# A change to a kernel

A Trainium2 kernel in Tile. Each change is traced through the code before it is run; then its result is given, and at the end why.

## The inputs

From the reference program:

~~~python
D_MODEL = 1024
BATCH = 1
SEQ = 512
DEPTH = 2
HEAD_DIM = 64
NA_HEADS = 8
DIFF_HEADS = 4
GQA_Q_HEADS = 8
GQA_KV_HEADS = 2
BRANCH_WIDTH = 512
N_BRANCHES = 3
D_FF = 2816
GRID_W = 64
NA_WIN_ROWS = 8
NA_WIN_COLS = 16
WINDOW = 128
BLOCK = 128
T5_BUCKETS = 32
T5_MAX_DIST = 128
T5_HEADS = DIFF_HEADS + GQA_Q_HEADS
NEG_INF = -1e30
EPS = 1e-6
PROJ_SPLITS = (
    NA_HEADS * HEAD_DIM, NA_HEADS * HEAD_DIM, NA_HEADS * HEAD_DIM,
    DIFF_HEADS * 2 * HEAD_DIM, DIFF_HEADS * 2 * HEAD_DIM, DIFF_HEADS * 2 * HEAD_DIM,
    GQA_Q_HEADS * HEAD_DIM, GQA_KV_HEADS * HEAD_DIM, GQA_KV_HEADS * HEAD_DIM,
)
W_IN_COLS = sum(PROJ_SPLITS)
PROJ_OFFSETS = tuple(sum(PROJ_SPLITS[:i + 1]) for i in range(len(PROJ_SPLITS) - 1))
kernel_name = "hybrid_parallel_gated_encoder"
_drawn_inputs = setup_inputs
def setup_inputs(seed: int = 0) -> dict:
    key = jax.random.key(seed)
    ks = jax.random.split(key, 16)
    def nrm(k, shape, scale):
        return jax.random.normal(k, shape, jnp.float32) * scale
    return {
        "x": nrm(ks[0], (BATCH, SEQ, D_MODEL), 1.0),
        "w_in": nrm(ks[1], (DEPTH, D_MODEL, W_IN_COLS), D_MODEL ** -0.5),
        "w_branch": nrm(ks[2], (DEPTH, N_BRANCHES, BRANCH_WIDTH, D_MODEL), BRANCH_WIDTH ** -0.5),
        "w_gate": nrm(ks[3], (DEPTH, D_MODEL, N_BRANCHES * D_MODEL), D_MODEL ** -0.5),
        "b_gate": nrm(ks[4], (DEPTH, N_BRANCHES * D_MODEL), 0.02),
        "w_o": nrm(ks[5], (DEPTH, D_MODEL, D_MODEL), D_MODEL ** -0.5),
        "norm_g": 1.0 + nrm(ks[6], (DEPTH, 3, D_MODEL), 0.02),
        "final_g": 1.0 + nrm(ks[7], (D_MODEL,), 0.02),
        "ffn_w_gate": nrm(ks[8], (DEPTH, 2, D_MODEL, D_FF), D_MODEL ** -0.5),
        "ffn_w_up": nrm(ks[9], (DEPTH, 2, D_MODEL, D_FF), D_MODEL ** -0.5),
        "ffn_w_down": nrm(ks[10], (DEPTH, 2, D_FF, D_MODEL), D_FF ** -0.5),
        "na_rpb": nrm(ks[11], (DEPTH, NA_HEADS, 2 * NA_WIN_ROWS - 1, 2 * NA_WIN_COLS - 1), 0.1),
        "diff_lambda": nrm(ks[12], (DEPTH, 4, HEAD_DIM), 0.1),
        "diff_subln_g": 1.0 + nrm(ks[13], (DEPTH, 2 * HEAD_DIM), 0.02),
        "gqa_sink": nrm(ks[14], (DEPTH, GQA_Q_HEADS), 0.5),
        "rel_bias_table": nrm(ks[15], (T5_BUCKETS, T5_HEADS), 0.1),
    }
def setup_inputs(seed=0):
    import zlib
    import numpy as np
    out = dict(_drawn_inputs(seed))
    spreads = {}
    factors = {'b_gate': 8.0,
     'final_g': 2.855,
     'na_rpb': 6.242,
     'diff_lambda': 2.699,
     'diff_subln_g': 4.578,
     'gqa_sink': 8.0}
    for name, (base, spread) in spreads.items():
        noise = np.random.default_rng([zlib.crc32(name.encode()), seed]).standard_normal(out[name].shape)
        drawn = base * np.exp(spread * noise) if base else spread * noise
        out[name] = __import__('jax').numpy.asarray(drawn.astype(out[name].dtype))
    for name, factor in factors.items():
        out[name] = (out[name] * factor).astype(out[name].dtype)
    return out
~~~

## The kernel

This version passes the check below. Parts that the changes do not touch are left out, as marked.

~~~python
import math
from contextlib import ExitStack
import numpy as np
import concourse.bass as bass
import concourse.tile as tile
from concourse import mybir
from concourse.masks import make_identity
from concourse._compat import with_exitstack
F32 = mybir.dt.float32
F32R = mybir.dt.float32r
AF = mybir.ActivationFunctionType
ALU = mybir.AluOpType
P = 128
S = 512
D = 1024
KC = D // P
DEPTH = 2
FF = 2816
MF = FF // P
GRID = 64
ROWS = S // GRID
H = S // 2
NEG = 1e30
BIG = 3e38
# ... lines 25 to 32 stand in the diff
    const = ctx.enter_context(tc.tile_pool(name="const", bufs=1))
    xpool = ctx.enter_context(tc.tile_pool(name="xpool", bufs=1))
    wpool = ctx.enter_context(tc.tile_pool(name="wpool", bufs=4))
    work = ctx.enter_context(tc.tile_pool(name="work", bufs=4))
    small = ctx.enter_context(tc.tile_pool(name="small", bufs=6))
    dram = ctx.enter_context(tc.tile_pool(name="dram", bufs=1, space=bass.MemoryType.DRAM))
    psum = ctx.enter_context(tc.tile_pool(name="psum", bufs=1, space=bass.MemoryType.PSUM))
# ... lines 40 to 47 stand in the diff
        residual[m] = dram.tile([P, S], F32, tag=f"d_x{step}_{m}", name="d_x")
        nc.gpsimd.dma_start(residual[m], t)
    ng = const.tile([P, DEPTH * 3 * KC], F32, tag="ng", name="ng")
    nc.scalar.dma_start(ng, a["norm_g"])
# ... lines 52 to 58 left out
    def weights(src, width=1024):
        raw = wpool.tile([P, 1024], F32, tag="raw", name="raw", bufs=3)
        hi = wpool.tile([P, 1024], F32R, tag="whi", name="whi")
        lo = wpool.tile([P, 1024], F32R, tag="wlo", name="wlo")
        for c in range(0, src.shape[-1], width):
            w = slice(c, min(c + width, src.shape[-1]))
            nc.sync.dma_start(raw[:, w], src[:, w])
            nc.scalar.copy(hi[:, w], raw[:, w])
            nc.vector.tensor_tensor(out=lo[:, w], in0=raw[:, w], in1=f(hi[:, w]), op=ALU.subtract)
        return hi, lo
    def parted(src, dst=None):
        hi = wpool.tile([P, 1024], F32R, tag="whi", name="whi")
        lo = wpool.tile([P, 1024], F32R, tag="wlo", name="wlo")
        nc.scalar.copy(hi, src)
        nc.vector.tensor_tensor(out=lo, in0=src, in1=f(hi), op=ALU.subtract)
        return hi, lo
    def mm_tile():
        return psum.tile([P, S], F32, tag="mm", name="mm", bufs=3)
    def st_tile():
        return psum.tile([P, S], F32, tag="t", name="st", bufs=2)
    def product(ps, wparts, xhi, xlo):
        n = len(wparts)
        for k, (wh, wl) in enumerate(wparts):
            nc.tensor.matmul(ps, wh, xhi[k], start=k == 0, stop=False)
            nc.tensor.matmul(ps, wh, xlo[k], start=False, stop=False)
        for k, (wh, wl) in enumerate(wparts):
            nc.tensor.matmul(ps, wl, xhi[k], start=False, stop=k == n - 1)
    def cols(w, n, width=P):
        return [(w[0][:, i * width : (i + 1) * width], w[1][:, i * width : (i + 1) * width]) for i in range(n)]
    def split(src, pool, tag, bufs=None):
        hi = pool.tile([P, S], F32R, tag=tag, name=tag, bufs=bufs)
        nc.scalar.copy(hi, src)
        lo = pool.tile([P, S], F32R, tag=tag, name=tag, bufs=bufs)
        nc.vector.tensor_tensor(out=lo, in0=src, in1=f(hi), op=ALU.subtract)
        return hi, lo
    class Norm:
# ... lines 95 to 100 left out
        def parts(self, k, xk):
            g = self.gain[:, k : k + 1]
            hi = xpool.tile([P, S], F32R, tag=f"h{k}", name=f"h{k}")
            nc.scalar.activation(hi, xk, AF.Copy, scale=g)
            lo = xpool.tile([P, S], F32R, tag=f"l{k}", name=f"l{k}")
# ... lines 106 to 115 left out
        def sums(self):
# ... lines 117 to 119 left out
        def finish(self):
            pb = spread(self.rs)
            rb = work.tile([P, S], F32, tag="rb", name="rb", bufs=1)
            nc.scalar.copy(rb, pb)
            self.rb = rb
    def rstd(sq, scale, rt, rs):
        ps = st_tile()
# ... lines 127 to 139 left out
    def reversed_view(t, last, dims):
        return bass.AP(tensor=t.tensor, offset=t.offset + last, ap=[list(t.ap[0]), *[[-s, n] for s, n in dims]])
    hot = []
    tab = small.tile([32, 36], F32, tag="tab", name="tab", bufs=1)
    def table_loads(fp):
        nc.gpsimd.memset(tab, 0.0)
        hot.extend(fp.tile([32, 512], F32, tag="g", name="hot", bufs=GBUFS) for _ in range(2))
# ... lines 147 to 150 left out
    def position_tables(fp):
        for i in range(2):
            ps = st_tile()
            nc.tensor.matmul(ps[0:36, :], tab, hot[i], start=True, stop=True)
            td = fp.tile([36, 512], F32, tag="g", name="td", bufs=GBUFS)
# ... lines 156 to 159 left out
                nc.gpsimd.dma_start(d_gqa[:, 0:256], td[0:8, 256:512])
            else:
                nc.vector.memset(td[0:8, 128:256], NEG)
                nc.gpsimd.dma_start(d_gqa[:, 256:512], td[0:8, 0:256])
# ... lines 164 to 170 stand in the diff
            nc.gpsimd.dma_start(bg, a["b_gate"][l])
            sg = small.tile([P, 1], F32, tag=f"sg{l}", name="sg", bufs=1)
# ... lines 173 to 179 stand in the diff
            own.append([bg, sg, sink, lq])
    def small_values(fp):
        for l in range(DEPTH):
            bg, sg, sink, lq = own[l]
# ... lines 184 to 188 left out
            lp = fp.tile([P, 2, 64], F32, tag="g", name="lp", bufs=GBUFS)
            nc.vector.tensor_tensor(out=lp, in0=lq[:, :, 0, :], in1=lq[:, :, 1, :], op=ALU.mult)
# ... lines 191 to 193 left out
            nlam = small.tile([P, 1], F32, tag=f"nlam{l}", name="nlam", bufs=1)
            nc.vector.tensor_tensor(out=nlam, in0=ls[:, 1:2], in1=ls[:, 0:1], op=ALU.subtract)
            nc.vector.tensor_scalar_add(nlam, nlam, -lam_init)
            own[l] = bg, sg, sink, nsink, nlam
    def advance(m, ps, rb, fp, nxt):
        t = x_tile(m)
        room = quarters(fp)
        d, sq = [room[:, n : n + 2, :].rearrange("p a c -> p (a c)") for n in (0, 2)]
        nc.vector.scalar_tensor_tensor(out=d, in0=ps, scalar=0.5, in1=rb, op0=ALU.mult, op1=ALU.mult)
        nc.vector.tensor_tensor(out=t, in0=d, in1=t, op=ALU.add)
        x_keep(m, t, nxt.step)
        nxt.chunk(m, t, lambda: sq)
    def ffn(l, i, h, nxt=None):
        with tc.tile_pool(name="ffn", bufs=1) as fp:
# ... lines 208 to 214 stand in the diff
            for m in range(2 if first else 0, MF):
# ... lines 216 to 224 stand in the diff
                wu = weights(a["w_gu"][l, i, m, 1])
                pg = mm_tile()
                product(pg, cols(wg, KC), h.hi, h.lo)
                if m == 0:
                    h.sums()
                pu = mm_tile()
# ... lines 231 to 245 stand in the diff
                for c in range(0, MF, 8):
                    n = min(8, MF - c)
                    parts.append((c, n, cols(weights(a["w_down"][l, i, m, :, c * P : (c + n) * P]), n)))
                ps = mm_tile()
                for c, n, w in parts:
                    for k in range(n):
                        nc.tensor.matmul(ps, w[k][0], ghi[c + k], start=c + k == 0, stop=False)
                        nc.tensor.matmul(ps, w[k][0], glo[c + k], start=False, stop=False)
                    for k in range(n):
                        nc.tensor.matmul(ps, w[k][1], ghi[c + k], start=False, stop=c + k == MF - 1)
                advance(m, ps, h.rb, fp, nxt)
# ... lines 257 to 264 stand in the diff
        t = quarters(fp).rearrange("p a c -> p (a c)")
        gn, un = t[:, 0:S], t[:, S : 2 * S]
        nc.vector.tensor_tensor(out=gn, in0=pg, in1=h.rb, op=ALU.mult)
        nc.scalar.activation(gn, gn, AF.Silu)
        nc.vector.tensor_tensor(out=un, in0=pu, in1=gn, op=ALU.mult)
        keep(fp, un, ghi, glo)
    class Sides:
        def __init__(self, fp, h, p, xs):
            e, o = p, 4 + p
            t = []
            for k in (e, o):
                x = xs[k]
                if x is None:
                    x = x_tile(k)
# ... lines 279 to 317 stand in the diff
            wh, wl = w
            for k, (bh, bl) in enumerate(b):
                nc.tensor.matmul(ps, wh[k], bh, start=start and k == 0, stop=False, skip_group_check=True)
                nc.tensor.matmul(ps, wh[k], bl, start=False, stop=False, skip_group_check=True)
            for k, (bh, bl) in enumerate(b):
                nc.tensor.matmul(ps, wl[k], bh, start=False, stop=stop and k == 3, skip_group_check=True)
        def side(n):
            return [s.t[n - 1] for s in sides]
        pa = mm_tile().rearrange("p (a c) -> p a c", a=2)
        pr = psum.tile([P, 2, H], F32, tag="s", name="pr", bufs=2)
        pv = psum.tile([P, 2, H], F32, tag="t", name="pv", bufs=2)
# ... lines 329 to 351 stand in the diff
            (wpool.tile([P, 1024], F32R, tag="whi", name="whi"), wpool.tile([P, 1024], F32R, tag="wlo", name="wlo"))
            for _ in range(4)
        ]
        ps = [mm_tile(), mm_tile(), mm_tile(), psum.tile([P, S], F32, tag="av", name="av", bufs=1)]
        xs = [None] * KC
        raws = [wpool.tile([P, 1024], F32, tag="raw", name="raw", bufs=3) for _ in range(3)]
        raws.append(fp.tile([P, 1024], F32, tag="sum", name="raw4", bufs=2))
        def load(k, queue):
            xs[k] = fp.tile([P, S], F32, tag="g", name="xf", bufs=GBUFS)
            queue.dma_start(xs[k], a["xT"][k])
        def fetch(n, w, queue):
            queue.dma_start(raws[n][:, w], a["w_gu"][l, i, n // 2, n % 2][:, w])
        def part(n, w):
            (hi, lo), raw = ws[n], raws[n]
            nc.scalar.copy(hi[:, w], raw[:, w])
            nc.vector.tensor_tensor(out=lo[:, w], in0=raw[:, w], in1=f(hi[:, w]), op=ALU.subtract)
        pairs = [slice(k * P, (k + 2) * P) for k in range(0, KC, 2)]
        for j, w in enumerate(pairs):
# ... lines 370 to 376 left out
        for k in range(KC):
            h.parts(k, xs[k])
            if k % 2 == 0:
                for n in range(4):
                    part(n, pairs[k // 2])
            for n in range(4):
                wk = slice(k * P, (k + 1) * P)
# ... lines 384 to 390 stand in the diff
            for k in range(KC):
                wk = slice(k * P, (k + 1) * P)
                nc.tensor.matmul(ps[n], ws[n][1][:, wk], h.hi[k], start=False, stop=k == KC - 1)
            if n == 1:
                h.sums()
            if n == 2:
                h.finish()
        gated(h, fp, ps[0], ps[1], ghi, glo)
# ... lines 399 to 407 stand in the diff
        pt = psum.tile([P, 4, P], F32, tag="t", name="t", bufs=2)
        for j in range(4):
# ... lines 410 to 416 stand in the diff
        ss = small.tile([P, 8], F32, tag="ss", name="ss", bufs=1)
        rs = small.tile([P, 8], F32, tag="rsf", name="rs", bufs=1)
        hr = rs[:, 4:8]
        nc.vector.tensor_scalar_mul(hr, h.rs[:, 0:4], 0.5)
        def rows(t, e):
            return at(out, 16 * t * D + e, [[D, 16], [GRID * D, ROWS], [1, half]])
        def chunk(c, e):
            return cols(weights(a["w_last"][e, c]), 2, half)
        def add(ps, w, c, t):
            ts = slice(t * P, (t + 1) * P)
            for k, (wh, wl) in enumerate(w):
                g, n = 2 * c + k, MF - 1
                nc.tensor.matmul(ps, ghi[g][:, ts], wh, start=g == 0, stop=False)
                nc.tensor.matmul(ps, glo[g][:, ts], wh, start=False, stop=False)
                nc.tensor.matmul(ps, ghi[g][:, ts], wl, start=False, stop=g == n)
        def advanced(ps, t, e):
            x = xt[t][e]
            nc.vector.scalar_tensor_tensor(out=x, in0=ps, scalar=hr[:, t : t + 1], in1=x, op0=ALU.mult, op1=ALU.add)
# ... lines 435 to 437 left out
        n = MF // 2
        ps = [psum.tile([P, half], F32, tag=g, name=g, bufs=b) for g, b in (("mm", 3), ("mm", 3), ("mm", 3), ("av", 1))]
        for c in range(n):
# ... lines 441 to 446 stand in the diff
            nc.vector.tensor_scalar(pre[:, t : t + 1], ss[:, 2 * t : 2 * t + 1], 1.0 / D, EPS, op0=ALU.mult, op1=ALU.add)
            nc.vector.tensor_tensor(out=x, in0=x, in1=fg[:, :half], op=ALU.mult)
        ps = [psum.tile([P, half], F32, tag=g, name=g, bufs=b) for g, b in (("s", 2), ("s", 2), ("t", 2), ("t", 2))]
        for c in range(n - 4):
            w = chunk(c, 1)
            for t in range(4):
                add(ps[t], w, c, t)
        ws = [chunk(c, 1) for c in range(n - 4, n)]
        for t in range(4):
            for c, w in enumerate(ws):
                add(ps[t], w, n - 4 + c, t)
            x = advanced(ps[t], t, 1)
            r = rs[:, t : t + 1]
            nc.vector.tensor_scalar(r, ss[:, 2 * t + 1 : 2 * t + 2], 1.0 / D, pre[:, t : t + 1], op0=ALU.mult, op1=ALU.add)
            nc.gpsimd.tensor_tensor(out=r, in0=r, in1=nhalf[:, 0:1], op=ALU.pow)
            x0 = xt[t][0]
            nc.scalar.activation(x0, x0, AF.Copy, scale=r)
            nc.sync.dma_start(rows(t, 0), x0)
            nc.vector.scalar_tensor_tensor(out=x, in0=x, scalar=r, in1=fg[:, half:], op0=ALU.mult, op1=ALU.mult)
            nc.scalar.dma_start(rows(t, half), x)
    def mixer(l, h, nxt):
        with tc.tile_pool(name="mix", bufs=1) as mp:
            bg, sg, sink, nsink, nlam = own[l]
# ... lines 470 to 496 left out
            def qk(n):
# ... lines 498 to 505 left out
                yield
                k = scaled_by(pk, 1.0) if n == 0 else project(2 * n + 1, 1.0)
                ks = [stack(k, odd) for odd in range(2)]
                pairs[n] = qs, [(t, t) for t in ks]
                yield
            def v_half(src, emit):
                wa, wb = weights(src[0]), weights(src[1])
                w = cols(wa, 4, 256) + cols(wb, 4, 256)
                for t in range(4):
                    ts = slice(t * P, (t + 1) * P)
                    ps = mm_tile()[:, :256]
                    for k in range(KC):
                        nc.tensor.matmul(ps, h.hi[k][:, ts], w[k][0], start=k == 0, stop=False)
                        nc.tensor.matmul(ps, h.lo[k][:, ts], w[k][0], start=False, stop=False)
                    for k in range(KC):
                        nc.tensor.matmul(ps, h.hi[k][:, ts], w[k][1], start=False, stop=k == KC - 1)
                    emit(t, ps, h.rs[:, t : t + 1])
                    if t % 2:
# ... lines 524 to 540 stand in the diff
                        pv = ps[t][:, half * 256 : half * 256 + 256].rearrange("p (h d) -> p h d", d=64)
                        nc.scalar.activation(v[:, :, 0:64], pv, AF.Copy, scale=r)
                        nc.vector.scalar_tensor_tensor(
                            out=v[:, :, 64:P], in0=pv, scalar=r, in1=f(v[:, :, 0:64]), op0=ALU.mult, op1=ALU.subtract
                        )
                        v_na[half].append(v)
                yield
            def v_diff(half):
                blocks = []
                v_d.append(blocks)
                def emit(t, ps, r):
                    v = mp.tile([P, 2, 256], F32R, tag="v", name="vd", bufs=8)
                    nc.scalar.activation(v[:, 0, :], ps, AF.Copy, scale=r)
                    nc.vector.scalar_tensor_tensor(
                        out=v[:, 1, :], in0=ps, scalar=r, in1=f(v[:, 0, :]), op0=ALU.mult, op1=ALU.subtract
                    )
                    blocks.append(v)
                yield from v_half(a["w_v"][l, half], emit)
# ... lines 559 to 563 left out
            def l_tile():
                return mp.tile([P, S], F32, tag="lg", name="lg", bufs=5)
# ... lines 566 to 605 left out
            def attend_na(pair):
# ... lines 607 to 609 left out
                for odd in range(2):
                    head = 2 * pair + odd
                    rp = work.tile([P, 640], F32, tag="acc", name="rp", bufs=1)
                    src = a["na_rpb"]
# ... lines 614 to 621 left out
                    bias = mp.tile([P, 3, 32, ROWS], F32, tag="pb", name="nab", bufs=2)
# ... lines 623 to 630 left out
                    tot = small.tile([P, 4], F32, tag="tot", name="tot")
# ... lines 632 to 640 left out
                    for j in range(4):
# ... lines 642 to 648 left out
                        softmax(
                            p,
                            ps,
                            bias[:, (0, 1, 1, 2)[j]].rearrange("p c r -> p (c r)"),
                            BIG,
                            negm[:, j : j + 1],
                            tot[:, j : j + 1],
                        )
                        nc.vector.reciprocal(tot[:, j : j + 1], tot[:, j : j + 1])
                        nc.scalar.activation(p, p, AF.Copy, scale=tot[:, j : j + 1])
                        yield after(2, lambda j=j, p=full, turned=turned: turned(j, p))
            def attend_diff(head):
                q, k = pairs.pop(4 + head)
                v = v_d[head // 2]
# ... lines 663 to 669 stand in the diff
                    for b in range(4):
                        nc.tensor.transpose(pt[:, b, :], p[:, b * P : (b + 1) * P], ident)
                    nc.scalar.copy(ph[:, :, jj, :], pt)
                    nc.vector.tensor_tensor(out=pl[:, :, jj, :], in0=pt, in1=f(ph[:, :, jj, :]), op=ALU.subtract)
                    if jj:
                        return lambda: gather(half, ph, pl)
                def gather(half, ph, pl):
                    if half == 0:
                        held.append(av_tile())
# ... lines 679 to 681 left out
                    for b in range(4):
                        e = slice((head % 2) * P, (head % 2) * P + P)
                        hi = ph[:, b].rearrange("p a c -> p (a c)")
                        lo = pl[:, b].rearrange("p a c -> p (a c)")
                        for vp, pp in ((v[b][:, 0, e], hi), (v[b][:, 0, e], lo), (v[b][:, 1, e], hi)):
# ... lines 687 to 702 left out
                for half in range(2):
                    ph = mp.tile([P, 4, 2, P], F32R, tag="pt", name="ph", bufs=4)
                    pl = mp.tile([P, 4, 2, P], F32R, tag="pt", name="pl", bufs=4)
                    for jj in range(2):
                        j = 2 * half + jj
                        negm = small.tile([P, 4], F32, tag="negm", name="negm")
                        tot = small.tile([P, 4], F32, tag="tot", name="tot")
                        pc = []
                        for c in range(2):
                            ps = s_tile()
                            scores(ps, q[c], k[c], slice(j * P, j * P + P), slice(0, S))
                            pc.append(l_tile())
                            softmax(
                                pc[c],
                                ps,
                                bias[:, 48 - 16 * j : 112 - 16 * j].rearrange("p c r -> p (c r)"),
                                BIG,
                                negm[:, c : c + 1],
                                tot[:, c : c + 1],
                            )
# ... lines 723 to 729 stand in the diff
                        )
                        yield lambda half=half, jj=jj, p=pc[0], ph=ph, pl=pl: turn(half, jj, p, ph, pl)
            def attend_gqa(pair):
                q, kd, v = q_gqa[pair], kv_gqa[0], kv_gqa[1]
                y = mp.tile([P, S], F32, tag="y", name="y", bufs=2)
                g = pair // 2
                for odd in range(2):
                    head = 2 * pair + odd
                    bias = mp.tile([P, 384], F32, tag="pb", name="cb", bufs=2)
                    nc.sync.dma_start(bias, at(d_gqa, head * 512, [[1, P], [1, 384]]))
                    negm = small.tile([P, 4], F32, tag="negm", name="negm")
                    tot = small.tile([P, 4], F32, tag="tot", name="tot")
                    ph = mp.tile([P, 10, P], F32R, tag="pt", name="ph", bufs=4)
                    pl = mp.tile([P, 10, P], F32R, tag="pt", name="pl", bufs=4)
                    def folded(odd=odd, ph=ph, pl=pl):
                        fold(
                            y,
                            gather([b[:, g] for b in v], ph, pl),
                            odd,
                            lambda ap: ap.rearrange("p (c r) -> p r c", r=ROWS),
                            lambda ap: ap.rearrange("p (r c) -> p r c", c=GRID),
                        )
                        if odd:
                            ys[2].append(split(y, mp, "yp", 12))
                    def turned(j, p, ph=ph, pl=pl, folded=folded):
                        turn(j, p, ph, pl)
                        return folded if j == 3 else None
                    for j in range(4):
                        i0, i1 = near(j)
                        w = (i1 - i0 + 1) * P
                        u = (i0 - j + 1) * P
                        ps = s_tile()[:, :w]
                        scores(ps, (q[odd], q[odd]), kd[g], slice(j * P, j * P + P), slice(i0 * P, i0 * P + w))
                        p = l_tile()[:, :w]
                        softmax(p, ps, reversed_view(bias, 383 - u, [[1, w]]), nsink[:, head : head + 1], negm[:, j : j + 1], tot[:, j : j + 1])
                        se = small.tile([P, 1], F32, tag="se", name="se")
                        nc.scalar.activation(se, negm[:, j : j + 1], AF.Exp, bias=sink[:, head : head + 1])
                        nc.vector.tensor_tensor(out=tot[:, j : j + 1], in0=tot[:, j : j + 1], in1=se, op=ALU.add)
                        nc.vector.reciprocal(tot[:, j : j + 1], tot[:, j : j + 1])
                        nc.scalar.activation(p, p, AF.Copy, scale=tot[:, j : j + 1])
                        yield after(2, lambda j=j, p=p, turned=turned: turned(j, p))
            def gate(i, m, tag="gate", bufs=3):
                w = weights(a["w_gate"][l, i, m])
                ps = mm_tile()
                product(ps, cols(w, KC), h.hi, h.lo)
                z = mp.tile([P, S], F32, tag="qn", name="z", bufs=2)
                nc.vector.tensor_tensor(out=z, in0=ps, in1=h.rb, op=ALU.mult)
                t = mp.tile([P, S], F32, tag=tag, name="gate", bufs=bufs)
                nc.scalar.activation(t, z, AF.Tanh, bias=bg[:, i * KC + m : i * KC + m + 1], scale=0.5)
                gates[i, m] = t
                yield
# ... lines 781 to 790 stand in the diff
                    if i > 0:
                        nc.vector.tensor_tensor(out=merged[m], in0=merged[m], in1=t, op=ALU.add)
                    if i == 2:
                        mh[m] = mp.tile([P, S], F32R, tag="qk", name="mh", bufs=12)
                        nc.scalar.copy(mh[m], merged[m])
                        ml[m] = mp.tile([P, S], F32R, tag="v", name="ml", bufs=8)
                        nc.vector.tensor_tensor(out=ml[m], in0=merged[m], in1=f(mh[m]), op=ALU.subtract)
                yield
            def gqa_keys():
                kq = project(20, 1.0, True)
                kd = []
                for g in range(2):
                    t = stack(kq, g)
# ... lines 804 to 809 stand in the diff
                vc = []
                for t in range(4):
                    v = mp.tile([P, 2, P], F32R, tag="v", name="vc", bufs=8)
                    pv = vt[:, t, :].rearrange("p (g d) -> p g d", d=64)
                    nc.scalar.copy(v[:, :, 0:64], pv)
                    nc.vector.tensor_tensor(out=v[:, :, 64:P], in0=pv, in1=f(v[:, :, 0:64]), op=ALU.subtract)
                    vc.append(v)
                kv_gqa.extend((kd, vc))
                yield
            def gqa_queries(pair):
                q = project(16 + pair, -0.125, True)
                q_gqa.append([stack(q, odd) for odd in range(2)])
                yield
            merged = [mp.tile([P, S], F32, tag=f"m{m}", name=f"m{m}") for m in range(KC)]
            mh, ml = [None] * KC, [None] * KC
# ... lines 825 to 840 left out
            def beside(attention, steps, n):
                flat = (x for g in steps for x in g)
                done = 0
                for i in range(8):
                    while done * 8 < n * (i + 1):
                        next(flat, None)
                        done += 1
                    step(next(attention))
                run([flat])
            def g0(*ms):
                return [gate(0, m) for m in ms]
            def g1(*ms):
                return [gate(1, m) for m in ms]
            run([qk(0), v_stacked()])
            beside(attend_na(0), [qk(1), *g0(0)], 3)
            beside(attend_na(1), [qk(2), *g0(1)], 3)
            beside(attend_na(2), [qk(3), *g0(2)], 3)
            beside(attend_na(3), [qk(4), v_diff(0)], 4)
# ... lines 859 to 866 stand in the diff
            last = [gate(2, 6), gate(2, 7)]
            while later:
                step(None)
                run([last.pop(0)] if last else [])
            run([merge(2, m) for m in range(4)])
            for m in range(KC):
# ... lines 873 to 879 stand in the diff
    def gain(l, i):
        return ng[:, (l * 3 + i) * KC : (l * 3 + i + 1) * KC]
    h = Norm(0, gain(0, 0))
# ... lines 883 to 892 left out
def _one_hot():
    rel = 511 - np.arange(1024)
    n = np.abs(rel)
    bucket = np.where(n < 8, n, 7 + np.sum(n[:, None] >= np.array(T5_STEPS), axis=1)) + 16 * (rel > 0)
# ... lines 897 to 917 left out
    o["w_gu"] = np.stack([_tiles(i["ffn_w_gate"], KC, MF), _tiles(i["ffn_w_up"], KC, MF)], axis=3)
# ... lines 919 to 964 left out
~~~

## The check

Each version is built for the chip and then run in the instruction-level simulator with its race detector on. The run must end, and the outputs must be finite and agree with the reference within bounds. A version can fail by a data race, a semaphore race, a deadlock, NaN or inf, wrong values, a read of memory that it has not written, or a refusal by the build. The simulator fills memory that was never written with NaN and refuses most reads of bytes that still belong to an earlier tile. Tile gives a tile its slot at its first write; tiles of one tag take their slots in the order in which the code first writes them, while other ready work may be reordered; a deadlock over slots is found when the kernel is built. The race detector takes semaphore waits and drains, with what follows from them, as order. Queue order serves between TensorE's matmuls and transposes, except in the row-tile case below; on another engine it does not order a compute instruction's write after an earlier compute instruction's read, whatever the distance. It also counts as data races, when nothing orders them, two engines on one PSUM bank and 32-partition quadrant, reads included; two matmuls from different row tiles of one tiling mode into one bank and quadrant; and two Pool instructions in which different Q7 cores both read or both write the same 16 partitions, the cores being counted from each operand's start partition. A wait on an engine's compute instruction covers its earlier compute instructions. Most reads of SBUF or PSUM bytes last written under another tensor's name are refused, padding included.

## Change 1, to the kernel above

~~~diff
--- before.py
+++ after.py
@@ -25,8 +25,8 @@
 EPS = 1e-6
 NA_WIN = (0, 64, 192, 256)
 T5_STEPS = (8, 12, 16, 23, 32, 46, 64, 91)
-SEVEN = (3, 4, 6, 7, 9, 10, 12, 13, 15, 16, 18, 19)
-GBUFS = 2 * (SEVEN[-1] + 1)
+PLAIN = 3
+GBUFS = 2 * MF
 @with_exitstack
 def encoder(ctx: ExitStack, tc: tile.TileContext, a: dict, out: bass.AP):
     nc = tc.nc
@@ -40,8 +40,9 @@
     def f(ap):
         return ap.bitcast(F32)
     residual = [a["xT"][k] for k in range(KC)]
-    def x_tile(m):
-        t = work.tile([P, S], F32, tag="x", name="x", bufs=2)
+    def x_tile(m, t=None):
+        if t is None:
+            t = work.tile([P, S], F32, tag="x", name="x", bufs=2)
         nc.gpsimd.dma_start(t, residual[m])
         return t
     def x_keep(m, t, step):
@@ -164,7 +165,7 @@
     own = []
     mask = small.tile([P, 3, 32], F32, tag="mask", name="mask", bufs=1)
     small.tile([P, 48], F32, tag="pad", name="pad", bufs=1)
-    def small_loads():
+    def small_loads(fp):
         nc.gpsimd.dma_start(mask, a["na_mask"])
         for l in range(DEPTH):
             bg = small.tile([P, 24], F32, tag=f"bg{l}", name="bg", bufs=1)
@@ -173,7 +174,7 @@
             nc.gpsimd.dma_start(sg, a["subln_g"][l])
             sink = small.tile([P, 8], F32, tag=f"sink{l}", name="sink", bufs=1)
             nc.gpsimd.dma_start(sink, a["gqa_sink"][l : l + 1, :].to_broadcast([P, 8]))
-            lq = work.tile([P, 2, 2, 64], F32, tag="x", name="lq", bufs=2)
+            lq = fp.tile([P, 2, 2, 64], F32, tag="g", name="lq", bufs=GBUFS)
             nc.gpsimd.dma_start(
                 lq.rearrange("p a b d -> p (a b d)"), a["diff_lambda"][l : l + 1, :].to_broadcast([P, 256])
             )
@@ -208,7 +209,6 @@
             ghi, glo = [], []
             first = l == 0 and i == 0
             xs = [None] * KC
-            xt = None
             if first:
                 xs = opening(l, i, h, fp, ghi, glo)
             sides = []
@@ -216,9 +216,10 @@
                 if m == 6 and first:
                     position_tables(fp)
                     small_values(fp)
-                if m in (SEVEN[1:] if first else SEVEN):
-                    if not sides:
-                        sides = [Sides(fp, h, p, xs) for p in range(4)]
+                if m >= PLAIN + first:
+                    if m == PLAIN + first:
+                        for s in sides:
+                            s.last()
                     seven(l, i, m, h, fp, sides, ghi, glo)
                     continue
                 wg = weights(a["w_gu"][l, i, m, 0])
@@ -231,15 +232,11 @@
                 product(pu, cols(wu, KC), h.hi, h.lo)
                 if m == 0:
                     h.finish()
-                if nxt is None and m >= MF - 2:
-                    xt = xt or x_room(fp)
-                    for k in range(4):
-                        x_turned(xt, 4 * (m - MF + 2) + k)
                 gated(h, fp, pg, pu, ghi, glo)
-                if m == (2 if first else 1):
+                if m == PLAIN + first - 2:
                     sides = [Sides(fp, h, p, xs) for p in range(4)]
             if nxt is None:
-                finish(fp, ghi, glo, xt, h)
+                finish(fp, ghi, glo, h)
                 return
             for m in range(KC):
                 parts = []
@@ -257,8 +254,7 @@
     def quarters(fp):
         return fp.tile([P, 5, H], F32, tag="gu", name="gu", bufs=2)
     def keep(fp, un, ghi, glo):
-        late = len(ghi) > SEVEN[-1]
-        hi, lo = split(un, fp, "side" if late else "g", 16 if late else GBUFS)
+        hi, lo = split(un, fp, "g", GBUFS)
         ghi.append(hi)
         glo.append(lo)
     def gated(h, fp, pg, pu, ghi, glo):
@@ -279,39 +275,45 @@
                 nc.scalar.activation(x, x, AF.Copy, scale=h.gain[:, k : k + 1])
                 t.append(x)
             b11, b12, b21, b22 = t[0][:, :H], t[0][:, H:], t[1][:, :H], t[1][:, H:]
-            raw = fp.tile([P, 4, H], F32, tag="sum", name="tsum", bufs=2)
-            t1, t2, t3, t4 = [raw[:, n, :] for n in range(4)]
-            nc.vector.tensor_tensor(out=t1, in0=b12, in1=b11, op=ALU.subtract)
-            nc.vector.tensor_tensor(out=t2, in0=b22, in1=t1, op=ALU.subtract)
+            one, two = [fp.tile([P, 2, H], F32, tag="g", name="tsum", bufs=GBUFS) for _ in range(2)]
+            t1, t2, t3, t4 = one[:, 0], one[:, 1], two[:, 0], two[:, 1]
+            nc.vector.tensor_tensor(out=t1, in0=b11, in1=b12, op=ALU.subtract)
+            nc.vector.scalar_tensor_tensor(out=t2, in0=t1, scalar=-1.0, in1=b22, op0=ALU.mult, op1=ALU.subtract)
             nc.vector.tensor_tensor(out=t3, in0=b22, in1=b12, op=ALU.subtract)
-            nc.vector.tensor_tensor(out=t4, in0=b21, in1=t2, op=ALU.subtract)
-            both = [split(raw[:, n : n + 2, :].rearrange("p a c -> p (a c)"), fp, "side", 16) for n in (0, 2)]
-            self.t = [(both[n // 2][0][:, n % 2 * H :][:, :H], both[n // 2][1][:, n % 2 * H :][:, :H]) for n in range(4)]
+            nc.vector.scalar_tensor_tensor(out=t4, in0=t2, scalar=-1.0, in1=b21, op0=ALU.mult, op1=ALU.subtract)
+            hi, lo = split(one.rearrange("p a c -> p (a c)"), fp, "side", 12)
+            both = fp.tile([P, S], F32R, tag="side", name="side", bufs=12)
+            self.halves(t3, both[:, :H], both[:, H:])
+            self.t = [(hi[:, :H], lo[:, :H]), (hi[:, H:], lo[:, H:]), (both[:, :H], both[:, H:])]
             self.b11 = h.hi[e][:, :H], h.lo[e][:, :H]
             self.b21 = h.hi[o][:, :H], h.lo[o][:, :H]
             self.b22 = h.hi[o][:, H:], h.lo[o][:, H:]
+            self.t4, self.b12 = t4, (h.hi[e][:, H:], h.lo[e][:, H:])
+        def halves(self, src, hi, lo):
+            nc.scalar.copy(hi, src)
+            nc.vector.tensor_tensor(out=lo, in0=src, in1=f(hi), op=ALU.subtract)
+        def last(self):
+            self.halves(self.t4, *self.b12)
+            self.t.append(self.b12)
     def seven(l, i, m, h, fp, sides, ghi, glo):
-        def raw(n):
-            t = wpool.tile([P, 1024], F32, tag="raw", name="raw", bufs=3)
-            nc.sync.dma_start(t, a["w_gu"][l, i, m, n])
-            return t, t[:, 0:S], t[:, S:]
-        ra, a11, a12 = raw(0)
-        wa = parted(ra)
-        rb, a21, a22 = raw(1)
+        gu = a["w_gu"][l, i, m]
+        sums = fp.tile([P, 2, S], F32, tag="sum", name="wsum", bufs=2)
+        nc.sync.dma_start(sums, gu.rearrange("n p c -> p n c")[:, :, 0:S])
+        sums = sums.rearrange("p n c -> p (n c)")
+        nc.gpsimd.dma_start(sums, gu[1], accum_op=ALU.add)
+        raw = wpool.tile([P, 1024], F32, tag="raw", name="raw", bufs=3)
+        nc.sync.dma_start(raw, gu[0])
+        a22 = work.tile([P, S], F32, tag="x", name="a22", bufs=2)
+        nc.sync.dma_start(a22, gu[1, :, S:])
+        wa = parted(raw)
         w22 = [fp.tile([P, S], F32R, tag=g, name=g) for g in ("w22h", "w22l")]
         nc.scalar.copy(w22[0], a22)
         nc.vector.tensor_tensor(out=w22[1], in0=a22, in1=f(w22[0]), op=ALU.subtract)
-        def two():
-            t = fp.tile([P, 1024], F32, tag="sum", name="wsum", bufs=2)
-            return t, t[:, 0:S], t[:, S:]
-        r1, s1, s3 = two()
-        nc.vector.tensor_tensor(out=s1, in0=a21, in1=a22, op=ALU.add)
-        nc.vector.tensor_tensor(out=s3, in0=a11, in1=a21, op=ALU.subtract)
-        w13 = parted(r1)
-        r2, s2, s4 = two()
-        nc.vector.tensor_tensor(out=s2, in0=s1, in1=a11, op=ALU.subtract)
-        nc.vector.tensor_tensor(out=s4, in0=a12, in1=s2, op=ALU.subtract)
-        w24 = parted(r2)
+        w31 = parted(sums)
+        s2, s4 = raw[:, :S], raw[:, S:]
+        nc.vector.tensor_tensor(out=s2, in0=sums[:, S:], in1=s2, op=ALU.add)
+        nc.vector.tensor_tensor(out=s4, in0=s2, in1=s4, op=ALU.add)
+        w24 = parted(raw)
         def blocks(w, at=0):
             return [[t[:, at + k * P : at + k * P + P] for k in range(4)] for t in w]
         def block_product(ps, w, b, start=False, stop=False):
@@ -329,23 +331,23 @@
         gu = quarters(fp)
         c11, c21, u2, u3 = gu[:, 0], gu[:, 3:5], gu[:, 4], gu[:, 2]
         block_product(pa[:, 0], blocks(wa), [s.b11 for s in sides], start=True)
-        block_product(pr[:, 0], blocks(w13), side(1), start=True)
         nc.scalar.copy(u2, pa[:, 0])
+        block_product(pr[:, 0], blocks(w31, S), side(1), start=True)
+        block_product(pa[:, 0], blocks(wa, S), [s.b21 for s in sides])
+        nc.scalar.copy(c11, pa[:, 0])
+        block_product(pr[:, 1], blocks(w31), side(3))
         block_product(pv[:, 0], blocks(w22), side(4), start=True, stop=True)
         nc.scalar.copy(pv[:, 1], pr[:, 0])
-        block_product(pa[:, 0], blocks(wa, S), [s.b21 for s in sides])
         block_product(pa[:, 1], blocks(w24), side(2), stop=True)
         nc.vector.tensor_tensor(out=u2, in0=pa[:, 1], in1=u2, op=ALU.add)
-        nc.scalar.copy(c11, pa[:, 0])
-        block_product(pr[:, 0], blocks(w24, S), [s.b22 for s in sides])
-        block_product(pr[:, 1], blocks(w13, S), side(3), stop=True)
+        block_product(pr[:, 0], blocks(w24, S), [s.b22 for s in sides], stop=True)
         nc.vector.tensor_tensor(out=gu[:, 1:3], in0=pr, in1=u2.unsqueeze(1).to_broadcast([P, 2, H]), op=ALU.add)
         nc.vector.tensor_tensor(out=c21, in0=pv, in1=u3.unsqueeze(1).to_broadcast([P, 2, H]), op=ALU.add)
         gn = gu[:, 0:2].rearrange("p a c -> p (a c)")
         un = c21.rearrange("p a c -> p (a c)")
         nc.vector.tensor_tensor(out=gn, in0=gn, in1=h.rb, op=ALU.mult)
         nc.scalar.activation(gn, gn, AF.Silu)
-        nc.vector.tensor_tensor(out=un, in0=un, in1=gn, op=ALU.mult)
+        nc.vector.scalar_tensor_tensor(out=un, in0=un, scalar=-1.0, in1=gn, op0=ALU.mult, op1=ALU.mult)
         keep(fp, un, ghi, glo)
     def opening(l, i, h, fp, ghi, glo):
         ws = [
@@ -384,7 +386,7 @@
                 nc.tensor.matmul(ps[n], ws[n][0][:, wk], h.hi[k], start=k == 0, stop=False)
                 nc.tensor.matmul(ps[n], ws[n][0][:, wk], h.lo[k], start=False, stop=False)
         table_loads(fp)
-        small_loads()
+        small_loads(fp)
         for k in range(KC):
             h.square(k, xs[k], lambda: fp.tile([P, S], F32, tag="g", name="sq", bufs=GBUFS))
         for n in range(4):
@@ -399,9 +401,7 @@
         gated(h, fp, ps[2], ps[3], ghi, glo)
         return xs
     def x_room(fp):
-        side = [fp.tile([P, S], F32, tag="side", name="xt", bufs=16) for _ in range(6)]
-        t = fp.tile([P, 2, S], F32, tag="sum", name="xt", bufs=2)
-        side += [t[:, 0], t[:, 1]]
+        side = [fp.tile([P, S], F32, tag="side", name="xt", bufs=12) for _ in range(8)]
         return [side[2 * t : 2 * t + 2] for t in range(4)]
     def x_turned(xt, k):
         t = x_tile(k)
@@ -410,7 +410,7 @@
             nc.tensor.transpose(pt[:, j, :], t[:, j * P : (j + 1) * P], ident)
         for j in range(4):
             nc.scalar.copy(xt[j][k // 4][:, k % 4 * P : (k % 4 + 1) * P], pt[:, j])
-    def finish(fp, ghi, glo, xt, h):
+    def finish(fp, ghi, glo, h):
         half = D // 2
         fg = fp.tile([P, D], F32, tag="sum", name="fg", bufs=2)
         nc.scalar.dma_start(fg, a["final_g"].to_broadcast([P, D]))
@@ -441,6 +441,10 @@
             w = chunk(c, 0)
             for t in range(4):
                 add(ps[t], w, c, t)
+            if c == 0:
+                xt = x_room(fp)
+            elif c <= KC:
+                x_turned(xt, c - 1)
         pre = small.tile([P, 4], F32, tag="pre", name="pre", bufs=1)
         for t in range(4):
             x = advanced(ps[t], t, 0)
@@ -524,17 +528,28 @@
                         yield
             def v_stacked():
                 ps = [mm_tile(), mm_tile(), mm_tile(), av_tile()]
-                for c in range(4):
+                def high(t, k, wh):
+                    ts = slice(t * P, (t + 1) * P)
+                    nc.tensor.matmul(ps[t], h.hi[k][:, ts], wh, start=k == 0, stop=False)
+                    nc.tensor.matmul(ps[t], h.lo[k][:, ts], wh, start=False, stop=False)
+                def low(t, k, wl):
+                    nc.tensor.matmul(ps[t], h.hi[k][:, t * P : (t + 1) * P], wl, start=False, stop=k == KC - 1)
+                for c in range(3):
                     w = cols(weights(a["w_va"][l, c]), 2, S)
-                    for k, (wh, wl) in enumerate(w, 2 * c):
+                    for k, (wh, _) in enumerate(w, 2 * c):
                         for t in range(4):
-                            ts = slice(t * P, (t + 1) * P)
-                            nc.tensor.matmul(ps[t], h.hi[k][:, ts], wh, start=k == 0, stop=False)
-                            nc.tensor.matmul(ps[t], h.lo[k][:, ts], wh, start=False, stop=False)
-                            nc.tensor.matmul(ps[t], h.hi[k][:, ts], wl, start=False, stop=k == KC - 1)
+                            high(t, k, wh)
+                    for k, (_, wl) in enumerate(w, 2 * c):
+                        for t in range(4):
+                            low(t, k, wl)
                     yield
+                w = cols(weights(a["w_va"][l, 3]), 2, S)
                 v_na.extend(([], []))
                 for t in range(4):
+                    for k, (wh, _) in enumerate(w, 6):
+                        high(t, k, wh)
+                    for k, (_, wl) in enumerate(w, 6):
+                        low(t, k, wl)
                     r = h.rs[:, t : t + 1]
                     for half in range(2):
                         v = mp.tile([P, 4, P], F32R, tag="v", name="vn", bufs=8)
@@ -663,7 +678,8 @@
                 db = work.tile([P, 640], F32, tag="acc", name="db", bufs=1)
                 nc.sync.dma_start(db[:, 0:560], at(d_diff, head * 1024, [[1, 16], [64, 8], [1, 560]]))
                 bias = mp.tile([P, 112, ROWS], F32, tag="pb", name="dpb", bufs=2)
-                nc.gpsimd.tensor_copy(out=bias, in_=reversed_view(db, 559, [[1, 112], [GRID, ROWS]]))
+                for c in range(0, 112, 28):
+                    nc.gpsimd.tensor_copy(out=bias[:, c : c + 28], in_=reversed_view(db, 559 - c, [[1, 28], [GRID, ROWS]]))
                 held = []
                 def turn(half, jj, p, ph, pl):
                     pt = t_tile()
@@ -723,7 +739,7 @@
                             if c == 0:
                                 yield None
                         nc.vector.reciprocal(tot[:, 0:2], tot[:, 0:2])
-                        nc.vector.tensor_tensor(out=tot[:, 1:2], in0=tot[:, 1:2], in1=nlam, op=ALU.mult)
+                        nc.scalar.activation(tot[:, 1:2], tot[:, 1:2], AF.Copy, scale=nlam)
                         nc.scalar.activation(pc[1], pc[1], AF.Copy, scale=tot[:, 1:2])
                         nc.vector.scalar_tensor_tensor(
                             out=pc[0], in0=pc[0], scalar=tot[:, 0:1], in1=pc[1], op0=ALU.mult, op1=ALU.add
@@ -781,10 +797,15 @@
             def merge(i, mm):
                 yh, yl = [t[0] for t in ys[i]], [t[1] for t in ys[i]]
                 w = cols(weights(a["w_branch"][l, i, mm]), 8)
-                for odd in range(2):
+                both = [mm_tile(), mm_tile()]
+                for k in range(4):
+                    for ps, (wh, _) in zip(both, (w[k], w[4 + k])):
+                        nc.tensor.matmul(ps, wh, yh[k], start=k == 0, stop=False)
+                        nc.tensor.matmul(ps, wh, yl[k], start=False, stop=False)
+                for odd, ps in enumerate(both):
                     m = 2 * mm + odd
-                    ps = mm_tile()
-                    product(ps, w[4 * odd : 4 * odd + 4], yh, yl)
+                    for k in range(4):
+                        nc.tensor.matmul(ps, w[4 * odd + k][1], yh[k], start=False, stop=k == 3)
                     t = gates.pop((i, m))
                     o = merged[m] if i == 0 else t
                     nc.vector.scalar_tensor_tensor(out=o, in0=t, scalar=1.0, in1=ps, op0=ALU.add, op1=ALU.mult)
@@ -804,6 +825,7 @@
                     kd.append((t, swapped(t)))
                 yield
                 vf = project(21, 1.0, True)
+                yield
                 vt = t_tile()
                 for t in range(4):
                     nc.tensor.transpose(vt[:, t, :], vf[:, t * P : (t + 1) * P], ident)
@@ -859,8 +881,8 @@
             beside(attend_diff(0), [qk(5), (None,), (None,), merge(0, 0), *g0(3, 4), merge(0, 1)], 8)
             beside(attend_diff(1), [g0(5)[0], merge(0, 2), qk(6), v_diff(1)], 6)
             beside(attend_diff(2), [*g0(6, 7), qk(7)], 4)
-            beside(attend_diff(3), [merge(0, 3), gqa_keys(), gqa_queries(0), *g1(0, 1)], 6)
-            beside(attend_gqa(0), [*g1(2), *[gqa_queries(p) for p in (1, 2, 3)], merge(1, 0), *g1(3)], 6)
+            beside(attend_diff(3), [merge(0, 3), gqa_keys(), gqa_queries(0), *g1(0, 1)], 7)
+            beside(attend_gqa(0), [*g1(2), *[gqa_queries(p) for p in (1, 2, 3)], merge(1, 0), *g1(3)], 5)
             beside(attend_gqa(1), [*g1(4), merge(1, 1), *g1(5, 6), merge(1, 2), *g1(7)], 6)
             beside(attend_gqa(2), [merge(1, 3), *[gate(2, m, "v", 8) for m in range(3)]], 4)
             beside(attend_gqa(3), [gate(2, 3, "v", 8), *[gate(2, m) for m in (4, 5)]], 3)
@@ -873,7 +895,7 @@
                 w = weights(a["w_o"][l, m])
                 ps = mm_tile()
                 product(ps, cols(w, KC), mh, ml)
-                t = x_tile(m)
+                t = x_tile(m, l_tile())
                 nc.vector.scalar_tensor_tensor(out=t, in0=ps, scalar=0.5, in1=t, op0=ALU.mult, op1=ALU.add)
                 x_keep(m, t, nxt.step)
                 nxt.chunk(m, t, lambda: mp.tile([P, S], F32, tag="sq", name="sq", bufs=2))
~~~

### Trace

1. The diff, in order.
- Constants: `SEVEN` becomes `PLAIN = 3`; `GBUFS` goes from 2*(19+1) = 40 to 2*22 = 44.
- `x_tile` accepts a destination; `lq` moves from tag "x" to tag "g".
- `ffn`: every m from 3 (4 in the first FFN) uses `seven`; `last()` runs just before; x transposes move to `finish`.
- `keep` always uses "g"; `Sides` gets new signs, two "g" tiles, "side" with 12 buffers, and a deferred t4 stored over the b12 halves of h.
- `seven`: sums built by an accumulating DMA, `a22` in tag "x", new matmul order, a -1 on `un`.
- `finish`: `x_room` and `x_turned` inside the c loop.
- `v_stacked`, diff bias copy, `nlam` scaling on ACT, `merge` order, one more yield in `gqa_keys`, step counts 7 and 5, `l_tile` for the mixer's last x.

2. Space. "g" and "side" tiles are each [P, 512] F32, 2 KiB. Before: 40+16 = 56 slots; after: 44+12 = 56. "sum" stays at 2 x 4 KiB, and `a22` and `lq` fit existing sizes. There is no growth.

3. "g" slots. In the first FFN these are written: xs 8, hot 2, lq 2, sq 7, tsum 8, td 2, lp 2, and ghi/glo 44, which is 75 in total through 44 slots. Can the 44 persistent ones be satisfied? xs ends with `Sides` at m=2. `one` ends at its split, and `two` ends at `last()` at m=4. hot, lq, td and lp end at m=6. At m=6 the ghi/glo tiles number 12, so early use stays below 44. The last pair, at m=21, finds only 42 ghi/glo tiles live. A fixed ring would collide, but the earlier version also wrote 61 tiles through 40 slots with persistent ones from the middle, so slots come from a free pool. No cycle.

4. "side": each `Sides` writes hi, lo and `both`, so 4*3 = 12, all live until the last `seven`. `x_room` takes 8 of these; first writes come in `x_turned(xt, 0)` at c=1, after every `seven` matmul. Their release does not depend on `finish`. Closed.

5. Loop trips. First FFN: m=2 is plain and builds sides (4-2 = 2), m=3 is plain, m=4 calls `last()` then `seven`. Others: m=0, 1, 2 plain, sides at m=1, `last()` at 3. `last` overwrites `h.hi[e][:, H:]` and `h.lo[e][:, H:]`. Does anything still read b12? Plain products read whole h tiles, but none follow in this FFN. `seven` reads b11, b21, b22 and `t`. The list `t` has three entries, then `append` makes side(4) = t4. The overwrite waits for the matmuls through Tile's WAR tracking, and the bytes stay under the h tile's own name.

6. Algebra. Let A row 1 be gate and row 2 be up, with up negated: a21' = -a21, a22' = -a22. The first DMA gives sums = [a11, a21]. The accumulate with `gu[1]` = [a21, a22] gives [a11+a21, a21+a22] = [S3', -S1'].
`s2` = sums[S:]+a11 = -S2'; `s4` = s2+a12 = S4'.
On B: t1 = b11-b12 = -T1. t2 = -t1-b22 = -T2. t3 = T3. t4 = -t2-b21 = T2-b21 = T4.
Products: `blocks(w31, S)` with side(1) gives S1'T1 = P5. `blocks(w31)` with side(3) gives P7. `blocks(w24)` with side(2) gives P6. `blocks(w24, S)` with b22 gives P3. w22 with side(4) gives a22*T4 = -P4', which is what C21 adds.
Then gu[:,1] = P5+P3+U2 = C12, gu[:,2] = P7+U2 = U3, gu[:,3] = U3-P4' and gu[:,4] = U3+P5. Row 2 is the negated up product, and `scalar=-1.0` restores it before multiplying by gn. Signs agree.

7. The accumulating DMA. Is it legal and ordered? The Trainium skill's DMA page allows accumulate only from GpSimd, and this is `nc.gpsimd.dma_start`, F32 on both sides. The page warns that an accumulate loses another access landing in between. The earlier write of `sums` is on the sync queue, so the same-tile WAW makes Tile wait on its completion. `parted(sums)` and the s2 add are RAW on the accumulate. Shapes: `w_gu` is stacked on axis 3, so `gu` is [2, P, 1024] and the rearranged slice is [P, 2, 512], equal to the tile.

8. In-place raw. `wa = parted(raw)` reads raw on ACT and DVE; s2 and s4 then overwrite exactly their own input ranges, so there is no shifted overlap. Tile waits on the ACT read. whi/wlo hold wa, w31 and w24, three of four buffers, released by that trip's matmuls.

9. PSUM in `seven`. pa, pr and pv are one bank each (2*256*4 = 2 KiB). The first matmul into pa[:,0] clears that bank's bits, so pa[:,1] later overwrites with start False. pr[:,0] starts and pr[:,1] then overwrites likewise. The skill's PSUM page gives the whole 2 KiB bank as the zero region. No second start reaches either bank.
u2 is copied before P2 is added, c11 after it. pv[:,1] copies P5 before P3 is added to pr[:,0]. pv's only start precedes the ACT write. Each engine pair on a bank is a tracked same-bank dependency within one tensor. The moved `stop` does not alter the bits.

10. `finish`. n = 11; `x_room` runs at c=0 and `x_turned` 0..7 at c=1..8, so all eight are emitted before `advanced(ps[t], t, 0)`. `xt` is bound before the closure is called. Transposes use tag "t" while the accumulators hold mm and av, so banks differ; the second pass takes "t" after the ACT copies release it.

11. `v_stacked`. For c=0..2, k is 0..5, high then low; the last block does k=6,7 per t. Every k gets three products once, start only at k=0 and stop at k=7. `h.rs` is now read one trip earlier than before; where `run` and the start of `qk` place it is left out, so nothing is concluded against it.

12. Bias copy: c = 0, 28, 56, 84; element (c+x, r) reads 559-c-x-64r, the same as before, with minimum 559-111-448 = 0. All four Pool instructions start at partition 0, so each core keeps its 16 partitions.
The `nlam` scale is a [P,1] SBUF pointer on ACT, and reciprocal before it and the next ACT read after it are tracked.

13. `merge`: two of three mm tiles, w[k] and w[4+k], then w[4*odd+k][1]; the same twelve products per output, with one start per bank.
Step counts: `attend_diff(3)` now runs one step per i up to i=6. With n=5, `merge(1, 0)`, the fifth item, moves from i=5 to i=6, so ys[1] is no less complete. `run([flat])` drains the remaining gate, and the gate tag keeps its order. The new yield leaves `vf` live across one attention step; its tag is left out, but its transposes need only t tiles.

14. `x_tile(m, l_tile())`: [P, S] from a five-slot tag whose attention users come earlier; the DMA writes the tile before the add reads it.

15. Weighing. No fault was met. The riskiest new access is the accumulating DMA onto `sums`, closed by the same-tile WAW wait; next is the b12 overwrite, closed by `m >= PLAIN + first` ending plain products. Residual doubt lies in hidden tags and in rounding, with 18 or 19 chunks per FFN on the seven-product path in place of 11 or 12. The forecast is a pass.

Verdict before the run: it passes the check (chance of passing: 86 in 100).

### Result

The version passed the check.

## Why change 1 passed

A near version deadlocked:

~~~text
DeadlockException: Deadlock detected!
Tile a22_596 (needed by I-597, InstDMACopy from kernel.py::307) is waiting for a slot of tag 'x' of pool 'work' (bufs=2); all of that tag's slots are held by lq_286, lq_294.
Tile raw_1262 (needed by I-1263, InstDMACopy from kernel.py::305) is waiting for a slot of tag 'raw' (without tag= or offset=, a tile's tag is its name) of pool 'wpool' (bufs=3); all of that tag's slots are held by raw_1010, raw_1136, raw_884.
Tile pr_907 (needed by I-923, InstMatmult from kernel.py::322) is waiting for a slot of tag 's' of pool 'psum' (bufs=2); all of that tag's slots are held by pr_617, pr_743.
[cut]
~~~

From that version to this one:

~~~diff
--- before.py
+++ after.py
@@ -166,5 +166,5 @@
     mask = small.tile([P, 3, 32], F32, tag="mask", name="mask", bufs=1)
     small.tile([P, 48], F32, tag="pad", name="pad", bufs=1)
-    def small_loads():
+    def small_loads(fp):
         nc.gpsimd.dma_start(mask, a["na_mask"])
         for l in range(DEPTH):
@@ -175,5 +175,5 @@
             sink = small.tile([P, 8], F32, tag=f"sink{l}", name="sink", bufs=1)
             nc.gpsimd.dma_start(sink, a["gqa_sink"][l : l + 1, :].to_broadcast([P, 8]))
-            lq = work.tile([P, 2, 2, 64], F32, tag="x", name="lq", bufs=2)
+            lq = fp.tile([P, 2, 2, 64], F32, tag="g", name="lq", bufs=GBUFS)
             nc.gpsimd.dma_start(
                 lq.rearrange("p a b d -> p (a b d)"), a["diff_lambda"][l : l + 1, :].to_broadcast([P, 256])
@@ -387,5 +387,5 @@
                 nc.tensor.matmul(ps[n], ws[n][0][:, wk], h.lo[k], start=False, stop=False)
         table_loads(fp)
-        small_loads()
+        small_loads(fp)
         for k in range(KC):
             h.square(k, xs[k], lambda: fp.tile([P, S], F32, tag="g", name="sq", bufs=GBUFS))
~~~

The easiest place to break was tag "x" of pool `work`, with `bufs=2`. In the first FFN `seven` starts at m=4 and writes `a22` there. The two `lq` tiles are written in `small_loads`, inside `opening`, and are last read in `small_values`, which is called at `if m == 6 and first:`. The line that keeps this right is `lq = fp.tile(... tag="g", name="lq", bufs=GBUFS)`.

The near version left `lq` in "x". Its message names `a22_596` waiting while "all of that tag's slots are held by lq_286, lq_294".

The rest of the cycle is likely, since the message is cut. `small_values` must write `lp` in tag "g". Tiles of one tag are first written in code order, a rule the check states. So `lp` comes after the ghi/glo pairs of m=4 and m=5, which need `seven`, which needs `a22`. The waits on `raw_1262` and `pr_907` are likely backlog behind it.

Before the change `lq` also stood in "x" safely. There `a22` was half of a "raw" tile, `Sides` used the preloaded `xs`, and the next "x" write, in `advance`, came after m=6. In "g" the pool is large enough: 44 slots, with 12 ghi/glo tiles by m=6.

On a chip. No chip run of this version is shown, and a pass in the simulator leaves that open.

The trace in hindsight. The forecast was right, but no step tested the deciding lifetime. Step 2 saw only that "`a22` and `lq` fit existing sizes". Step 3 ended "No cycle" from counts in "g" (75 tiles, 44 slots, recounted correctly) and did not ask who held tag "x" at m=4. The free-pool inference and the release of `lq` at m=6 do support the pass.

The recounts of the Winograd signs (step 6), the DMA order (step 7) and the step counts (step 13) hold. Step 11 left the place of `h.rs` open, and step 13 left the tag of `vf` open, both on left-out lines. The pass settles both for the check, and also the rounding doubt of step 15.

To carry over. When a change puts a new tile into a small shared tag, list which earlier tiles of that tag are still unread at its first write, and whether their last reader must itself wait, through another tag's write order, for the new tile.
